# A change to a kernel

A Trainium2 kernel in raw Bass. Each change is traced through the code before it is run; then its result is given, and at the end why.

## The inputs

From the reference program:

~~~python
D_MODEL = 1024
BATCH = 1
SEQ = 512
DEPTH = 2
HEAD_DIM = 64
N_ATTN_HEADS = 8
ATTN_WIDTH = N_ATTN_HEADS * HEAD_DIM
DILATED_PATTERNS = ((128, 1), (512, 4), (2048, 16))
ROPE_THETA = 10000.0
NEG_INF = -1e30
N_DELTA_HEADS = 4
DELTA_DK = 128
DELTA_DV = 128
DELTA_K_WIDTH = N_DELTA_HEADS * DELTA_DK
DELTA_V_WIDTH = N_DELTA_HEADS * DELTA_DV
DELTA_CONV = 4
DELTA_CHUNK = 64
MIX_WIDTH = ATTN_WIDTH + DELTA_V_WIDTH
IN_COLS = 3 * ATTN_WIDTH + 2 * DELTA_K_WIDTH + 2 * DELTA_V_WIDTH + 2 * N_DELTA_HEADS
D_FF = 2816
FFN_CONV = 3
EPS = 1e-6
CHUNK = 64
POOL_WIDTH = D_MODEL // 2
POOL_WINDOWS = (2, 4, 8, 16)
N_POOL_GROUPS = len(POOL_WINDOWS)
POOL_GROUP = POOL_WIDTH // N_POOL_GROUPS
ATTN_WIDTH_2 = D_MODEL - POOL_WIDTH
N_HEADS = ATTN_WIDTH_2 // HEAD_DIM
ROPE_DIM = HEAD_DIM // 4
ROPE_THETA_2 = 500000.0
IDX_HEADS = 8
IDX_DIM = 64
IDX_ROPE_DIM = IDX_DIM // 4
TOPK_MAX = 256
Q_BLOCK = 64
D_FF_2 = 4 * D_MODEL
IN_WIDTH = sum(SPLITS)
def setup_inputs(seed=0):
    out = dict(first_inputs(seed))
    for name, value in second_inputs(seed + 1).items():
        if name != "x":
            out[name + "_2"] = value
    return out
def setup_inputs(seed=0):
    import zlib
    import numpy as np
    out = dict(_drawn_inputs(seed))
    spreads = {}
    factors = {'ffn_conv_b': 3.306,
     'g_pre_mix_2': 3.429,
     'pool_scale_2': 4.934,
     'g_post_mix_2': 4.716,
     'g_pre_ffn_2': 4.478,
     'g_post_ffn_2': 5.022}
    for name, (base, spread) in spreads.items():
        noise = np.random.default_rng([zlib.crc32(name.encode()), seed]).standard_normal(out[name].shape)
        drawn = base * np.exp(spread * noise) if base else spread * noise
        out[name] = __import__('jax').numpy.asarray(drawn.astype(out[name].dtype))
    for name, factor in factors.items():
        out[name] = (out[name] * factor).astype(out[name].dtype)
    return out
~~~

## The kernel

This version passes the check below. Parts that the changes do not touch are left out, as marked.

~~~python
from contextlib import ExitStack
import math
import numpy as np
import concourse.bass as bass
from concourse import mybir
F32 = mybir.dt.float32
F32R = mybir.dt.float32r
I32 = mybir.dt.int32
ALU = mybir.AluOpType
ACT = mybir.ActivationFunctionType
AX_X = mybir.AxisListType.X
P = 128
S = 512
# ... lines 14 to 22 left out
HN = 4
# ... lines 24 to 154 left out
class Signal:
    def __init__(self, ctx, nc, name, per, credit=0):
        self.sem = ctx.enter_context(nc.semaphore(name))
# ... lines 158 to 163 left out
def build(nc, d):
    ctx = ExitStack()
    with ctx:
        def sb(name, shape, dt, c=ctx):
            return c.enter_context(nc.sbuf_tensor(name, shape, dt))
        def signal(name, first, second, credit=0):
            return Signal(ctx, nc, name, (first, second), credit)
# ... lines 171 to 191 left out
            hidH1 = sb("hidH1", [P, NJ, S], F32R, share)
            hidL1 = sb("hidL1", [P, NJ, S], F32R, share)
        with ExitStack() as share:
            qT1 = sb("qT1", [P, 4, S], F32, share)
            kT1 = sb("kT1", [P, 4, S], F32, share)
            v1 = sb("v1", [P, NT, S], F32, share)
            dq = sb("dq", [P, HN, S], F32, share)
            dk = sb("dk", [P, HN, S], F32, share)
            dv = sb("dv", [P, HN, S], F32, share)
            kdec = sb("kdec", [P, NT, HN, P], F32, share)
            qkT = sb("qkT", [P, NT, HN, P], F32, share)
            zT = sb("zT", [P, HN, S], F32, share)
            eb = [sb(f"eb{i}", [P, HN, P], F32, share) for i in range(2)]
            ab = [sb(f"ab{i}", [P, HN, P], F32, share) for i in range(2)]
            xb = [sb(f"xb{i}", [P, HN, P], F32, share) for i in range(2)]
            xtb = [sb(f"xtb{i}", [P, HN, P], F32, share) for i in range(2)]
            mb = [sb(f"mb{i}", [P, HN, P], F32, share) for i in range(2)]
            vn = sb("vn", [P, HN, P], F32, share)
            state = sb("state", [P, HN, P], F32, share)
            gv = sb("gv", [P, 324], F32, share)
            sc1 = sb("sc1", [P, 2, S], F32, share)
            pt1 = sb("pt1", [P, 2, S], F32, share)
            st1 = sb("st1", [P, 17], F32, share)
        with ExitStack() as share:
            mT2 = sb("mT2", [P, KD, S], F32, share)
            hidH2 = sb("hidH2", [P, HCH, S], F32R, share)
            hidL2 = sb("hidL2", [P, HCH, S], F32R, share)
            relu = sb("relu", [P, 2, S], F32, share)
            sq_sum2 = sb("sq_sum2", [P, S], F32, share)
        with ExitStack() as share:
            qT2 = sb("qT2", [P, 4, S], F32, share)
            kT2 = sb("kT2", [P, 4, S], F32, share)
            v2 = sb("v2", [P, NT, S], F32, share)
            iqT = sb("iqT", [P, 4, S], F32, share)
            ikT = sb("ikT", [P, S], F32, share)
            bias2 = sb("bias2", [P, 10 * P], F32, share)
            ir = sb("ir", [P, 2, S], F32, share)
            pu = sb("pu", [P, 2, S], F32, share)
            turn2 = sb("turn2_in", [P, 2, S], F32, share)
            pdH = sb("pdH", [P, 4, S], F32R, share)
            pdL = sb("pdL", [P, 4, S], F32R, share)
            iw = sb("iw", [P, NT, 8], F32, share)
            top8 = sb("top8", [P, 3, 8], F32, share)
            sc2 = sb("sc2", [P, 2, S], F32, share)
            pt2 = sb("pt2", [P, 2, S], F32, share)
            ao2 = sb("ao2", [P, 2, P], F32, share)
            st2 = sb("st2", [P, 17], F32, share)
            rope_r2 = sb("rope_r2", [P, 2, S], F32, share)
        bank = [ctx.enter_context(nc.psum_tensor(f"bank{i}", [P, S], F32)) for i in range(8)]
        ACC = bank[0:2]
        STAT = bank[2]
        DB = bank[0:3]
        SC = bank[3:5]
        PT, OA, TRO = bank[5:8]
        OSUM, R1, WARM = bank[5], bank[6], bank[4]
        def cst(name, a=0, b=None):
            o, n = CAT[name]
            return const[:, o + a:o + (n if b is None else b)]
        def prm(w, name, a, b):
            o = (PA2 if w.b else PA1)[name][0]
            return par[:, o + a:o + b]
        def prmd(w, name, i):
            return par[:, bass.ds(i + (PA2 if w.b else PA1)[name][0], 1)]
        loaded = [signal(f"loaded{s}", 16 * U1 // 2, 16 * U2 // 2) for s in range(2)]
        w_hi = signal("w_hi", U1, U2, 2)
        w_lo = signal("w_lo", U1, U2, 2)
        unit_done = signal("unit_done", U1, U2, 2)
        acc_free = [signal(f"acc_free{b}", GROUPS[0] // 2, (GROUPS[1] + 1 - b) // 2, 1) for b in range(2)]
        piece_ready = signal("piece_ready", *PIECES)
        piece_hi = signal("piece_hi", *PIECES)
        piece_lo = signal("piece_lo", *PIECES, 2)
        sq_ready = signal("sq_ready", 44, 32)
        sq_used = signal("sq_used", 44, 32, 2)
        sq_summed = signal("sq_summed", 2, 2)
        norm_root = signal("norm_root", 2, 2)
        norm_inv = signal("norm_inv", 2, 2)
        norm_spread = signal("norm_spread", 2, 2)
        rstd_ready = signal("rstd_ready", 2, 2)
        out_root = signal("out_root", 2, 2)
        out_inv = signal("out_inv", 2, 2)
        out_spread = signal("out_spread", 2, 2)
        x_ready = signal("x_ready", 2 * KD, 2 * KD, KD)
        h_high = signal("h_high", 2 * KD, 2 * KD)
        h_low = signal("h_low", 2 * KD, 2 * KD)
        acc_scaled = signal("acc_scaled", 12 + 2 * NJ, 0)
        par_loaded = signal("par_loaded", 16, 16)
        par_in = signal("par_in", 1, 1)
        gw_hi = signal("gw_hi", 1, 1)
        gw_lo = signal("gw_lo", 1, 1)
        gates_raw = signal("gates_raw", 1, 1)
        gates_copied = signal("gates_copied", 1, 1)
        gates_done = signal("gates_done", 1, 1)
        turned = signal("turned", 12, 17)
        turn_done = signal("turn_done", 12, 17, 2)
        sc_done = signal("sc_done", 32, 32)
        sc_read = signal("sc_read", 32, 32, 2)
        nmax = signal("nmax", 32, 32)
        prob = signal("prob", 32, 32)
        pt_done = signal("pt_done", 32, 32)
        pt_copied = signal("pt_copied", 32, 32)
        pv_done = signal("pv_done", 32, 32)
        oa_read = signal("oa_read", 32, 32)
        tro_done = signal("tro_done", 16, 16)
        conv_in = signal("conv_in", 12, 0)
        dn_act = signal("dn_act", 12, 0)
        l2_copied = signal("l2_copied", 8, 0)
        l2_rstd = signal("l2_rstd", 2, 0)
        l2_done = signal("l2_done", 2, 0)
        dn_root = signal("dn_root", 1, 0)
        dn_inv = signal("dn_inv", 1, 0)
        dn_rstd = signal("dn_rstd", 4, 0)
        z_ready = signal("z_ready", 4, 0)
        gate_a = signal("gate_a", 1, 0)
        gate_b = signal("gate_b", 1, 0)
        g_ready = signal("g_ready", 1, 0)
        kd_in = signal("kd_in", 1, 0)
        kd_out = signal("kd_out", 1, 0)
        state_zero = signal("state_zero", 1, 0)
        d_done = signal("d_done", EVENTS, 0)
        d_free = [signal(f"d_free{b}", len(range(b, EVENTS, 3)), 0) for b in range(3)]
        gr_exp = signal("gr_exp", 4, 0)
        e_in = signal("e_in", 4, 0)
        e_ready = signal("e_ready", 4, 0)
        qdec_ready = signal("qdec_ready", 4, 0)
        xt_ready = signal("xt_ready", 4, 0)
        lt_ready = signal("lt_ready", 20, 0)
        glu_in = signal("glu_in", 2 * NJ, 0)
        gelu_done = signal("gelu_done", NJ, 0)
        ix_done = signal("ix_done", 0, 32)
        ix_relu = signal("ix_relu", 0, 32)
        ix_used = signal("ix_used", 0, 32, 2)
        pool_done = signal("pool_done", 0, 4)
        cos_done = signal("cos_done", 0, 13)
        rope_scaled = signal("rope_scaled", 0, 1)
        const_in = ctx.enter_context(nc.semaphore("const_in"))
        const_rest = ctx.enter_context(nc.semaphore("const_rest"))
        x_in = [ctx.enter_context(nc.semaphore(f"x_in{q}")) for q in range(4)]
        pos_in = ctx.enter_context(nc.semaphore("pos_in"))
# ... lines 330 to 335 stand in the diff
            return sq[:, 0, :].rearrange("p (h c) -> p h c", c=P) if c % 2 else state[:, :, :]
        def per_head(ap, n=P):
            return ap.unsqueeze(2).broadcast_to([P, HN, n])
        def over_heads(ap, h=HN):
            return ap.unsqueeze(1).broadcast_to([P, h, ap.shape[-1]])
        def gcol(a, b=None):
            return gv[:, a:a + 16 if b is None else b]
        BA, XA, AX, E1, EBV, SP_, BETA, G_, SM, KDI, KD_, EG, GLB, BG, EA = (
            0, 32, 48, 64, 80, 96, 112, 128, 144, 208, 224, 240, 256, 288, 304)
        def tile4(a, t):
            return gv[:, a + 4 * t:a + 4 * t + 4]
        ao1 = rstd[:, 0:2 * P].rearrange("p (m c) -> p m c", c=P)
        ATT = ((qT1, kT1, v1, sc1, pt1, ao1, st1, 0, N_ATT1), (qT2, kT2, v2, sc2, pt2, ao2, st2, 4, N_ATT2))
        MX, NMX, SUM, RS = 0, 4, 8, 12
        def bias_of(b, i):
            if b == 0:
                return cst("count", S - P * (i + 1), S)
            o = P * (i * (i + 1) // 2)
            return bias2[:, o:o + P * (i + 1)]
        def att_step(n):
            return n // 2 % 4, n // 8, n % 2
        def att_place(w, i, dst):
            f0 = ATT[w.b][7]
            return dst[:, f0:f0 + 4, i * P:i * P + P]
        def xconv(c):
            return xb[c % 2][:, :, :].rearrange("p h c -> p (h c)")
        def turn_src(b, j):
            if b == 0:
                return mb[j % 2][:, :, :].rearrange("p h c -> p (h c)")
            return turn2[:, j % 2, :]
        def turn_dst(b, j):
            if b == 0:
                return (qT1, kT1)[j // 4][:, j % 4, :]
            if j == 0:
                return ikT[:, :]
            return (iqT, qT2, kT2)[(j - 1) // 4][:, (j - 1) % 4, :]
        def l2_stat(i):
            return (kdec, qkT)[i][:, :, :, :]
        DSTAT = bank[3:7]
        def rope_r(b):
            if b == 0:
                return [ab[m][:, :, :].rearrange("p h c -> p (h c)") for m in range(2)]
            return [rope_r2[:, m, :] for m in range(2)]
        def pre_weight(w, half, k):
            return prm(w, "preff", k, k + 1) if half else par_next[:, k:k + 1]
        def angles(i):
            return kdec[:, i, :, :].rearrange("p h c -> p (h c)")
        posi = qkT[:, 0, :, :].rearrange("p h c -> p (h c)").bitcast(I32)
        def gates_place(b):
            return pu[0:8, 0, :] if b else eb[0][0:8, :, :].rearrange("p h c -> p (h c)")
        def turn_of(b, u):
            if b == 0:
# ... lines 388 to 394 left out
        block = ctx.enter_context(nc.Block())
        @block.sync
        def _(sp):
# ... lines 398 to 425 left out
        def _(pool):
# ... lines 427 to 445 left out
            def level(w, t, l):
                pool.tensor_tensor(eb[t % 2][:, :, :], ab[t % 2][:, :, :],
# ... lines 448 to 522 left out
        def _(act):
# ... lines 524 to 545 left out
            def norm(w, half):
# ... lines 547 to 555 left out
                act.activation(root[:, 0, 0:NT], STAT[:, 0:NT], ACT.Sqrt, bias=cst("eps"),
# ... lines 557 to 562 left out
                act.activation(rstd[:, :], STAT[:, :], ACT.Copy).then_inc(rstd_ready.sem, 1)
# ... lines 564 to 571 left out
            def attention(w, n):
                q, k, v, sc, pt, ao, st, _, _ = ATT[w.b]
# ... lines 574 to 613 left out
            for L in range(LAYERS):
# ... lines 615 to 651 left out
                for kind, a, k in ORDER:
# ... lines 653 to 664 left out
                    elif kind == "pre":
                        for t in (2 * a, 2 * a + 1):
# ... lines 667 to 670 left out
                            if k == 0:
                                act.activation(xtb[t % 2][:, :, :], heads(DB[e % 3][:, :]), ACT.Exp).then_inc(gr_exp.sem, 1)
                                act.wait_ge(e_in.sem, e_in.at(w, t + 1))
                                act.activation(eb[t % 2][:, :, :], eb[t % 2][:, :, :], ACT.Exp).then_inc(e_ready.sem, 1)
# ... lines 675 to 693 left out
                act.activation(root[:, 0, :], TRO[:, 0:4 * NT], ACT.Sqrt, bias=cst("eps"),
# ... lines 695 to 784 left out
        def _(dve):
# ... lines 786 to 827 left out
            def copy_gates(w):
                dve.wait_ge(gates_raw.sem, gates_raw.at(w, 1))
                dve.tensor_tensor(gates_place(w.b), TRO[0:8, :], rstd[0:8, :], ALU.mult).then_inc(gates_copied.sem, 1)
# ... lines 831 to 861 left out
            def attention(w, n):
                q, k, v, sc, pt, ao, st, _, n0 = ATT[w.b]
# ... lines 864 to 886 left out
                if n % 8 == 2 and n >= 10:
# ... lines 888 to 890 left out
                    dve.tensor_copy(piece[:, f % 2, :], TRO[:, :]).then_inc(piece_ready.sem, 1)
# ... lines 892 to 937 left out
            def delta_pre(w, t, k):
                e = ev_pre(t, k)
                psum, free = heads(DB[e % 3][:, :]), d_free[e % 3].sem
                E, A, X, XT = (r[t % 2][:, :, :] for r in (eb, ab, xb, xtb))
# ... lines 942 to 967 left out
                    dve.tensor_tensor(XT, XT, psum, ALU.subtract).then_inc(free, 1)
                elif k == 19:
                    dve.tensor_tensor(kdec[:, t, :, :], psum, per_head(tile4(KD_, t)), ALU.mult)
                    dve.tensor_tensor(A, psum, per_head(tile4(BG, t)), ALU.mult)
                    dve.drain().then_inc(free, 1)
                elif k == 20:
                    dve.tensor_tensor(E, psum, per_head(tile4(BETA, t)), ALU.mult).then_inc(free, 1)
            def delta_scan(w, c, j):
                t, p0 = c // 2, c % 2 * CH
                e = ev_scan(c, j)
                if j == 0:
                    dve.wait_ge(d_done.sem, d_done.at(w, e + 1))
                    dve.tensor_tensor(vn[p0:p0 + CH, :, :], dv[p0:p0 + CH, :, t * P:t * P + P],
                                      DB[e % 3][p0:p0 + CH, :].rearrange("p (h c) -> p h c", c=P),
                                      ALU.subtract).then_inc(d_free[e % 3].sem, 1)
                elif j == 1:
                    dve.drain()
                    dve.wait_ge(d_done.sem, d_done.at(w, e + 1))
                    for h in range(HN):
                        a = GLB + 16 * (c % 2) + 4 * t + h
                        dve.scalar_tensor_tensor(state_of(c + 1)[:, h, :], state_of(c)[:, h, :], gv[:, a:a + 1],
                                                 DB[e % 3][:, h * P:h * P + P], ALU.mult, ALU.add)
                    dve.drain().then_inc(d_free[e % 3].sem, 1)
            def delta_out(w, h):
                dve.wait_ge(dn_rstd.sem, dn_rstd.at(w, h + 1))
                dve.wait_ge(z_ready.sem, z_ready.at(w, h + 1))
                new_piece(w, N_DN1 + h)
                dve.scalar_tensor_tensor(piece[:, h % 2, :], dq[:, h, :], prm(w, "dnorm", 0, 1),
                                         DSTAT[h][:, :], ALU.mult, ALU.mult)
                dve.drain()
                dve.tensor_tensor(piece[:, h % 2, :], piece[:, h % 2, :], zT[:, h, :],
                                  ALU.mult).then_inc(piece_ready.sem, 1)
            def rope_arguments():
                R, N, T, A = (angles(i) for i in (2, 1, 0, 3))
                dve.wait_ge(pos_in, 16)
                dve.tensor_copy(T, posi)
                dve.drain()
                dve.tensor_scalar(T, T, cst("invf"), None, ALU.mult)
                dve.drain()
                dve.tensor_scalar(N, T, 1.0 / (2 * math.pi), None, ALU.mult)
                dve.drain()
                dve.tensor_scalar(N, N, 12582912.0, None, ALU.add)
                dve.drain()
                dve.tensor_scalar(N, N, -12582912.0, None, ALU.add)
                dve.drain()
                for part in TWO_PI:
                    dve.scalar_tensor_tensor(T, N, -part, T, ALU.mult, ALU.add)
                    dve.drain()
                dve.tensor_scalar(R, T, PI_BELOW, -PI_BELOW, ALU.min, ALU.max)
                dve.drain()
                dve.tensor_scalar(A, R, -1.0, None, ALU.mult)
# ... lines 1019 to 1024 stand in the diff
            for L in range(LAYERS):
                w = Where(0, L)
                dve.memset(state[:, :, :], 0.0).then_inc(state_zero.sem, 1)
                dve.wait_ge(const_rest, 16)
                norm_scales(w)
                for u in range(28):
                    if 15 <= u < 23:
                        c = u - 15
                        dve.wait_ge(sq_used.sem, sq_used.at(w, 8 + c + 1))
                        dve.tensor_copy(l2_stat(c // 4)[:, c % 4, :, :], heads(STAT[:, :])).then_inc(l2_copied.sem, 1)
                    if 12 <= u < 24:
                        unit_scaled(w, u, ACC[u % 2][:, :], acc_scaled.sem)
                    elif u >= 24:
                        unit_scaled(w, u, zT[:, u - 24, :], acc_free[u % 2].sem)
                    if 1 <= u <= 12:
                        turn_finish(w, u - 1)
                    if u == 1 and L == 0:
                        rope_arguments()
                    if u == 3:
                        copy_gates(w)
                    if 12 <= u < 24:
                        convolve(w, u - 12)
                    if u == 5:
                        delta_gates(w)
                    if u == 7:
                        delta_gates_end(w)
                for i in range(2):
                    tile = (dq, dk)[i][:, :, :]
                    dve.wait_ge(l2_rstd.sem, l2_rstd.at(w, i + 1))
                    dve.tensor_tensor(tile, tile, l2_stat(i).rearrange("p t h c -> p t (h c)"),
                                      ALU.mult).then_inc(l2_done.sem, 1)
                dve.drain()
                for kind, a, k in ORDER:
                    if kind == "att":
                        attention(w, a)
                    elif kind == "small":
                        delta_small(w)
                    elif kind == "pre":
                        delta_pre(w, 2 * a, k)
                        delta_pre(w, 2 * a + 1, k)
                    else:
                        delta_scan(w, a, k)
                dve.wait_ge(dn_root.sem, dn_root.at(w, 1))
                dve.reciprocal(root[:, 1, :], root[:, 0, :]).then_inc(dn_inv.sem, 1)
                for h in range(HN):
                    delta_out(w, h)
                sum_output(w, 0)
                residual(w, 0, "post", (w, 1))
                dve.wait_ge(rstd_ready.sem, rstd_ready.at(w, 2))
                with dve.Fori(0, NJ // 2) as i:
                    for q in range(2):
# ... lines 1076 to 1142 left out
                other = sc2[:, (g + 1) % 2, 0:win]
                dve.tensor_tensor(other, src[:, 0:win], cst("icnt", 0, win), ALU.mult)
                new_piece(w, N_PD2 + g)
                dve.scalar_tensor_tensor(piece[:, g % 2, :], src, 1.0 / win, u, ALU.mult, ALU.subtract)
                dve.drain()
                dve.tensor_tensor(piece[:, g % 2, 0:win], other, u[:, 0:win], ALU.subtract)
                dve.drain().then_inc(piece_ready.sem, 1)
            for L in range(LAYERS):
                w = Where(1, L)
                dve.wait_ge(rope_ready, 1)
                norm_scales(w)
                for u in range(21):
                    if u == 0:
                        copy_gates(w)
                    if u == 2:
                        gate_scale(w)
                    for y in IX_AT.get(u + 1, ()):
                        index_score(w, y)
                    j = turn_of(1, u)
                    if j is not None:
                        turn_finish(w, j)
                    else:
                        pool_window(w, u - POOL_U)
                    for rounds in TOP_AT.get(u, ()):
                        top_round(rounds)
                for g in range(4):
                    a = 21 + g
                    dve.wait_ge(pool_done.sem, pool_done.at(w, g + 1))
                    new_piece(w, N_PY2 + g)
                    dve.tensor_scalar(piece[:, g % 2, :], ACC[a % 2][:, :], prm(w, "pscale", g, g + 1), None,
                                      ALU.mult).then_inc(acc_free[a % 2].sem, 1)
                    dve.drain().then_inc(piece_ready.sem, 1)
                for n in range(SLOTS):
                    attention(w, n)
                    if n in TOP_STEPS:
                        top_round(TOP_STEPS[n])
                sum_output(w, 0)
                residual(w, 0, "post", (w, 1))
                dve.wait_ge(rstd_ready.sem, rstd_ready.at(w, 2))
                for c in range(FCHUNKS):
                    with dve.Fori(0, HCH // 2) as i:
                        for s in range(2):
                            bk = (33 + s) % 2
                            dve.wait_ge(unit_done.sem, unit_done.at(w, i * 2 + 30 + 32 * c + s + 1))
                            dve.wait_ge(piece_hi.sem, piece_hi.at(w, i * 2 + N_HID2 + HCH * c + s - 1))
                            dve.scalar_tensor_tensor(relu[:, s, :], ACC[bk][:, :], 0.0, rstd[:, :], ALU.max,
                                                     ALU.mult).then_inc(acc_free[bk].sem, 1)
                def add_chunk(k):
                    bk = (49 + k) % 2
                    dve.wait_ge(unit_done.sem, unit_done.at(w, 46 + 32 * (FCHUNKS - 1) + 2 * k + 2))
                    dve.tensor_tensor(mT2[:, k, :], mT2[:, k, :], ACC[bk][:, :], ALU.add).then_inc(acc_free[bk].sem, 1)
                sum_output(w, 1, add_chunk)
# ... lines 1195 to 1200 stand in the diff
                     between=(), whole=(0, 0)):
                pe.wait_ge(w_lo.sem, w_lo.at(w, 2 * i2 + s + 1))
                if first:
                    pe.wait_ge(acc_free[bk].sem, acc_free[bk].at(w, a2))
                for k in range(tiles):
                    if pieces is not None:
                        n = whole[1] if whole[0] <= k < whole[1] else k + 1
                        pe.wait_ge(piece_lo.sem, piece_lo.at(w, pieces + n))
                    c = (w0 + k) * P
                    for j, (wt, rhs) in enumerate(((wH, rhs_hi(k)), (wL, rhs_hi(k)), (wH, rhs_lo(k)))):
                        mm = pe.matmul(ACC[bk][:, :], wt[:, s, c:c + P], rhs, start=first and k == 0 and j == 0,
                                       stop=last and k == tiles - 1 and j == 2)
                    for n, small in enumerate(between):
                        if k == n + tiles - 1 - len(between):
                            small()
                if done is None:
                    return mm
                mm.then_inc(unit_done.sem, 1)
            def h_hi(k):
                return hH[:, k, :]
            def h_lo(k):
                return hL[:, k, :]
            def token_sums(out, squares, **group):
                for t in range(NT):
                    mm = pe.matmul(out(t), squares[:, t * P:t * P + P], cst("ones", 0, 1), **group)
                return mm
            def add_token_sums(bank_, squares, first, last):
                for t in range(NT):
                    mm = pe.matmul(bank_[:, t:t + 1], squares[:, t * P:t * P + P], cst("ones", 0, 1),
                                   start=first and t == 0, stop=last and t == NT - 1)
                return mm
            def spread_tokens(bank_, inv):
                for t in range(NT):
                    mm = pe.matmul(bank_[:, t * P:t * P + P], inv[:, t:t + 1].broadcast_to([P, P]), ident,
                                   start=True, stop=True)
                return mm
            def first_pair(w, i2, banks, a2, half):
                r0 = SQ_NORM[w.b][half]
                for s in range(2):
                    pe.wait_ge(w_lo.sem, w_lo.at(w, 2 * i2 + s + 1))
                    pe.wait_ge(acc_free[banks[s]].sem, acc_free[banks[s]].at(w, a2[s]))
                for k in range(KD):
                    c = k * P
                    pe.wait_ge(h_high.sem, h_high.at(w, KD * half + k + 1))
                    for s in range(2):
                        for j, wt in enumerate((wH, wL)):
                            pe.matmul(ACC[banks[s]][:, :], wt[:, s, c:c + P], hH[:, k, :], start=k == 0 and j == 0,
                                      stop=False)
                    pe.wait_ge(sq_ready.sem, sq_ready.at(w, r0 + k + 1))
                    add_token_sums(STAT, sq[:, k % 2, :], k == 0, k == KD - 1).then_inc(sq_used.sem, 1)
                for s in range(2):
                    for k in range(KD):
# ... lines 1253 to 1259 left out
            def norm_scale(w, half):
                pe.wait_ge(norm_inv.sem, norm_inv.at(w, half + 1))
                spread_tokens(STAT, rtok).then_inc(norm_spread.sem, 1)
            def output_sum(w, half):
# ... lines 1264 to 1270 left out
                keep_warm(WARM, 10)
            def l2_sum(w, c):
# ... lines 1273 to 1277 left out
                pe.matmul(STAT[:, :], cst("ones"), sq[:, c % 2, :], start=True, stop=True).then_inc(sq_used.sem, 1)
# ... lines 1279 to 1298 left out
            def narrow(w):
                pe.wait_ge(gw_lo.sem, gw_lo.at(w, 1))
                for k in range(KD):
                    for j, (a, g) in enumerate(((hH, gwH), (hH, gwL), (hL, gwH))):
                        mm = pe.matmul(TRO[0:8, :], g[:, k * 8:k * 8 + 8], a[:, k, :],
# ... lines 1304 to 1309 left out
            def keep_warm(free, n):
                for _ in range(n):
                    pe.matmul(free[:, 0:P], cst("ones"), ident, start=True, stop=True)
            def attention(w, n):
                q, k, v, sc, pt, ao, st, _, n0 = ATT[w.b]
# ... lines 1315 to 1334 left out
                    pe.wait_ge(pt_copied.sem, pt_copied.at(w, m + 1))
                    if m:
                        pe.wait_ge(oa_read.sem, oa_read.at(w, m))
                    for j in range(i + 1):
                        mm = pe.matmul(OA[:, 0:HD], pt[:, m % 2, j * P:j * P + P],
                                       v[:, j, (2 * f + h) * HD:(2 * f + h) * HD + HD], start=j == 0, stop=j == i)
                    mm.then_inc(pv_done.sem, 1)
                if n >= 4 and n % 2 == 0:
                    p = (n - 4) // 2
                    pe.wait_ge(oa_read.sem, oa_read.at(w, 2 * p + 2))
                    if p % 4 == 0 and p >= 4:
                        pe.wait_ge(piece_ready.sem, piece_ready.at(w, n0 + p // 4))
                    pe.transpose(TRO[:, p % 4 * P:p % 4 * P + P], ao[:, p % 2, :], ident).then_inc(tro_done.sem, 1)
            def start(w, e, *operands):
                latest = {}
                for x_ in (e - 3, *operands):
                    latest[x_ % 3] = max(latest.get(x_ % 3, x_), x_)
                for b_, x_ in latest.items():
                    if x_ >= 0:
                        pe.wait_ge(d_free[b_].sem, d_free[b_].at(w, x_ // 3 + 1))
                return DB[e % 3]
            def delta_small(w):
                pe.wait_ge(g_ready.sem, g_ready.at(w, 1))
                for b in range(2):
                    pe.wait_ge(acc_free[b].sem, acc_free[b].at(w, 14))
                pe.wait_ge(l2_copied.sem, l2_copied.at(w, 8))
                out = start(w, 0)
                pe.matmul(out[:, 0:16], cst("upto"), gcol(G_, G_ + 16), start=True, stop=True)
                for i, name in enumerate(("even", "odd")):
                    pe.matmul(out[i * CH:i * CH + CH, 16:32], cst(name).broadcast_to([P, CH]), gcol(G_, G_ + 16),
                              start=True, stop=True)
                    mm = pe.matmul(out[:, 32 + 16 * i:48 + 16 * i], cst(name).broadcast_to([P, P]),
                                   gcol(G_, G_ + 16), start=True, stop=True)
                mm.then_inc(d_done.sem, 1)
            def delta_pre(w, t, k):
                operands = {5: (4,), 6: (5,), 7: (5,), 18: (17, 16), 21: (20, 18), 22: (19,)}.get(k, ())
                if k in (8, 11, 14, 17):
                    operands = (k - 2,)
                elif k in (9, 12, 15, 10, 13, 16):
                    operands = ((k - 1, k - 2) if k % 3 == 0 else (k - 2, k - 3))
                e = ev_pre(t, k)
                out = start(w, e, *(ev_pre(t, o) for o in operands))
                tc = slice(t * P, t * P + P)
                LT, A, X, XT, M = (r[t % 2] for r in (eb, ab, xb, xtb, mb))
                two = {}
                if k == 0:
                    two = {h: (gv[:, G_ + 4 * t + h:G_ + 4 * t + h + 1].broadcast_to([P, P]), cst("upto")) for h in range(HN)}
                elif k == 1:
                    two = {h: (gv[:, BETA + 4 * t + h:BETA + 4 * t + h + 1].broadcast_to([P, P]), ident) for h in range(HN)}
                elif k == 2:
                    pe.wait_ge(l2_done.sem, l2_done.at(w, 2))
                    two = {h: (dk[:, h, tc], dk[:, h, tc]) for h in range(HN)}
# ... lines 1387 to 1392 stand in the diff
                    pe.wait_ge(lt_ready.sem, lt_ready.at(w, 10 * (t // 2) + 2 * (l - 1) + t % 2 + 1))
                    two = {h: (LT[:, h, :], X[:, h, :]) for h in range(HN)}
                elif k in (6, 9, 12, 15):
                    two = {h: (XT[:, h, :], M[:, h, :]) for h in range(HN)}
                elif k in (7, 10, 13, 16, 18):
                    two = {h: (M[:, h, :], XT[:, h, :]) for h in range(HN)}
                elif k == 20:
                    pe.wait_ge(dn_act.sem, dn_act.at(w, 12))
                elif k == 21:
                    two = {h: (XT[:, h, :], LT[:, h, :]) for h in range(HN)}
                elif k == 22:
                    two = {h: (A[:, h, :], XT[:, h, :]) for h in range(HN)}
                for h in range(HN):
                    o = out[:, h * P:h * P + P]
                    if h in two:
                        mm = pe.matmul(o, two[h][0], two[h][1], start=True, stop=True)
                    elif k == 4:
                        mm = pe.transpose(o, XT[:, h, :], ident)
                    else:
                        mm = pe.transpose(o, (dk if k == 19 else dv)[:, h, tc], ident)
                mm.then_inc(d_done.sem, 1)
            def delta_scan(w, c, j):
                t, p0 = c // 2, c % 2 * CH
                cc = slice(c * CH, c * CH + CH)
                e = ev_scan(c, j)
                old = state_of(c)
                if j == 0:
                    last_state = (ev_scan(c - 1, 1),) if c else ()
                    out = start(w, e, ev_pre(t, 21), ev_pre(t, 22), *last_state)
                    if c == 0:
                        pe.wait_ge(state_zero.sem, state_zero.at(w, 1))
                    for h in range(HN):
                        mm = pe.matmul(out[p0:p0 + CH, h * P:h * P + P], dk[:, h, cc], old[:, h, :],
                                       start=True, stop=True)
                elif j == 1:
                    out = start(w, e, ev_scan(c, 0))
                    for h in range(HN):
                        mm = pe.matmul(out[:, h * P:h * P + P], kdec[p0:p0 + CH, t, h, :], vn[p0:p0 + CH, h, :],
                                       start=True, stop=True)
                else:
                    out = start(w, e)
                    pe.wait_ge(qdec_ready.sem, qdec_ready.at(w, t + 1))
                    for h in range(HN):
                        o = out[:, h * CH:h * CH + CH]
                        pe.matmul(o, old[:, h, :], dq[:, h, cc], start=True, stop=False)
                        mm = pe.matmul(o, vn[p0:p0 + CH, h, :], qkT[p0:p0 + CH, t, h, p0:p0 + CH],
                                       start=False, stop=True)
                mm.then_inc(d_done.sem, 1)
            with pe.Fori(0, LAYERS) as L:
                w = Where(0, L)
                first_pair(w, 0, (0, 1), (0, 0), 0)
                pe.wait_ge(const_rest, 16)
                for u in range(1, 28):
                    if u > 1:
                        unit(w, u // 2, u % 2, u % 2, u // 2, KD, h_hi, h_lo)
                    if u == 5:
                        pe.wait_ge(gates_copied.sem, gates_copied.at(w, 1))
                    if 1 <= u <= 12:
                        turn(w, u - 1)
                    if u == 5:
                        narrow_turn(w)
                    if u == 3:
                        narrow(w)
                    if 14 <= u < 22:
                        l2_sum(w, u - 14)
                for kind, a, k in ORDER:
# ... lines 1459 to 1464 stand in the diff
                        delta_pre(w, 2 * a + 1, k)
                    else:
                        delta_scan(w, a, k)
                start(w, EVENTS, EVENTS - 2, EVENTS - 1)
                keep_warm(ACC[0], 14)
                pe.wait_ge(piece_ready.sem, piece_ready.at(w, N_ATT1 + 4))
                for h in range(HN):
                    pe.wait_ge(sq_ready.sem, sq_ready.at(w, 16 + h + 1))
                    token_sums(lambda t, h=h: TRO[:, 4 * t + h:4 * t + h + 1], sq[:, h % 2, :], start=True,
                               stop=True).then_inc(sq_used.sem, 1)
                pe.wait_ge(dn_inv.sem, dn_inv.at(w, 1))
                for h in range(HN):
                    for t in range(NT):
                        mm = pe.matmul(DSTAT[h][:, t * P:t * P + P],
                                       root[:, 1, 4 * t + h:4 * t + h + 1].broadcast_to([P, P]), ident,
                                       start=True, stop=True)
                    mm.then_inc(dn_rstd.sem, 1)
                with pe.Fori(0, KD // 2) as i:
                    for s in range(2):
                        unit(w, i + 14, s, s, i + 14, KD, h_hi, h_lo, pieces=(N_ATT1, None)[s], whole=(0, 4))
                output_sum(w, 0)
                first_pair(w, 18, (0, 1), (18, 18), 1)
                with pe.Fori(1, NJ) as i:
                    for s in range(2):
                        unit(w, i + 18, s, s, i + 18, KD, h_hi, h_lo)
                with pe.Fori(0, KD // 2) as i:
                    for m in range(2):
                        for u in range(3):
                            y = 3 * m + u
                            unit(w, i * 3 + 40 + y // 2, y % 2, m, i + 40, min(8, NJ - 8 * u),
                                 lambda k, u=u: hidH1[:, 8 * u + k, :], lambda k, u=u: hidL1[:, 8 * u + k, :],
                                 first=u == 0, last=u == 2, pieces=N_HID1 + 8 * u if m == 0 else None)
                output_sum(w, 1)
            with pe.Fori(0, LAYERS) as L:
                w = Where(1, L)
                first_pair(w, 0, (0, 1), (0, 0), 0)
                for u in range(21):
                    if u > 1:
                        unit(w, u // 2, u % 2, u % 2, u // 2, KD, h_hi, h_lo,
                             between=[lambda y=y: index_logits(w, y) for y in IX_AT.get(u, ())])
                    if u == 2:
                        pe.wait_ge(gates_copied.sem, gates_copied.at(w, 1))
                    if u and turn_of(1, u - 1) is not None:
                        turn(w, turn_of(1, u - 1))
                    if u == 0:
                        narrow(w)
                    if u == 2:
                        narrow_turn(w)
                turn(w, turn_of(1, 20))
                for g in range(4):
                    a = 21 + g
# ... lines 1516 to 1521 stand in the diff
                    attention(w, n)
                    keep_warm(STAT, 3)
                with pe.Fori(0, KD // 2) as i:
                    for s in range(2):
                        unit(w, i + 11, s, (25 + s) % 2, i + 12 + s, KD, h_hi, h_lo, pieces=(N_PY2, None)[s],
                             whole=(4, 8))
                output_sum(w, 0)
                first_pair(w, 15, (1, 0), (16, 17), 1)
                for c in range(FCHUNKS):
                    with pe.Fori(1 - c, HCH // 2) as i:
                        for s in range(2):
                            unit(w, i + 15 + 16 * c, s, (33 + s) % 2, i + 12 * c + 16 + s, KD, h_hi, h_lo)
                    with pe.Fori(0, KD // 2) as i:
                        for m in range(2):
                            for s in range(2):
                                unit(w, i * 2 + 23 + 16 * c + m, s, (49 + m) % 2, i + 12 * c + 24 + m, KD,
                                     lambda k, s=s: hidH2[:, 8 * s + k, :], lambda k, s=s: hidL2[:, 8 * s + k, :],
                                     first=s == 0, last=s == 1,
                                     pieces=N_HID2 + HCH * c + 8 * s if m == 0 else None)
                output_sum(w, 1)
def tiles(a):
    return a.reshape(a.shape[0] // P, P, a.shape[1]).transpose(1, 0, 2)
def unit_of(a):
    u = tiles(a).reshape(P, -1)
    return np.pad(u, ((0, 0), (0, KD * P - u.shape[1])))
def columns(a, order):
    return [unit_of(a[:, c * P:c * P + P]) for c in order]
def channel_cols(a):
    return a.reshape(-1, P).T
def kernel(**inputs):
    import concourse.bacc as bacc
    from concourse.bass_utils import run_bass_kernel_spmd
    z = {k: np.ascontiguousarray(v) for k, v in inputs.items()}
    interleave = [c for j in range(NJ) for c in (j, NJ + j)]
    w0, w1, par0, par1 = [], [], [], []
    for l in range(LAYERS):
        win = z["w_in"][l]
        w0 += columns(win, range(28)) + columns(z["w_out"][l], range(KD)) + columns(z["ffn_w_in"][l], interleave)
        down = z["ffn_w_out"][l]
        for m in range(KD):
            w0 += [unit_of(down[r * P:min(r + 8, NJ) * P, m * P:m * P + P]) for r in (0, 8, 16)]
        fconv = z["ffn_conv_w"][l].reshape(FCONV, 2 * NJ, P)[:, interleave]
        par0.append(np.concatenate([
            channel_cols(z["norm_pre_mix"][l]), channel_cols(z["norm_post_mix"][l]),
            channel_cols(z["norm_pre_ffn"][l]), channel_cols(z["norm_post_ffn"][l]),
            z["dn_conv_w"][l].reshape(DCONV, 12, P).transpose(2, 1, 0).reshape(P, -1),
            z["dn_norm_w"][l][:, None],
            np.broadcast_to(z["dn_a_log"][l], (P, 4)), np.broadcast_to(z["dn_dt_bias"][l], (P, 4)),
            fconv.transpose(2, 1, 0).reshape(P, -1),
            z["ffn_conv_b"][l].reshape(2 * NJ, P)[interleave].T,
            tiles(win[:, 28 * P:]).reshape(P, -1)], axis=1))
        win = z["w_in_2"][l]
# ... lines 1574 to 1602 left out
~~~

## The check

Each version is built for the chip and then run in the instruction-level simulator with its race detector on. The run must end, and the outputs must be finite and agree with the reference within bounds. A version can fail by a data race, a semaphore race, a deadlock, NaN or inf, wrong values, a read of memory that it has not written, or a refusal by the build. The simulator fills memory that was never written with NaN and refuses most reads of bytes that still belong to an earlier tile. The race detector takes semaphore waits and drains, with what follows from them, as order. Queue order serves between TensorE's matmuls and transposes, except in the row-tile case below; on another engine it does not order a compute instruction's write after an earlier compute instruction's read, whatever the distance. It also counts as data races, when nothing orders them, two engines on one PSUM bank and 32-partition quadrant, reads included; two matmuls from different row tiles of one tiling mode into one bank and quadrant; and two Pool instructions in which different Q7 cores both read or both write the same 16 partitions, the cores being counted from each operand's start partition. A wait on an engine's compute instruction covers its earlier compute instructions. Most reads of SBUF or PSUM bytes last written under another tensor's name are refused, padding included.

## Change 1, to the kernel above

~~~diff
--- before.py
+++ after.py
@@ -330,6 +330,7 @@
         rope_sin_in = ctx.enter_context(nc.semaphore("rope_sin_in"))
         rope_ready = ctx.enter_context(nc.semaphore("rope_ready"))
         stored = ctx.enter_context(nc.semaphore("stored"))
+        warm_in = ctx.enter_context(nc.semaphore("warm_in"))
         def heads(ap):
             return ap.rearrange("p (h c) -> p h c", c=P)
         def state_of(c):
@@ -1019,6 +1020,7 @@
                 dve.drain()
                 dve.tensor_tensor(A, A, R, ALU.max)
                 dve.drain().then_inc(rope_sin_in, 1)
+            dve.memset(eb[0][:, 0, :], 1.0).then_inc(warm_in, 1)
             dve.wait_ge(const_in, 16)
             dve.wait_ge(par_loaded.sem, par_loaded.at(Where(0, 0), 16))
             lows(Where(0, 0), 0)
@@ -1195,6 +1197,9 @@
                 residual(w, 1, "postff", layer_after(w))
         @block.tensor
         def _(pe):
+            pe.wait_ge(warm_in, 1)
+            for _ in range(30):
+                pe.matmul(WARM[:, 0:P], eb[0][:, 0, :], eb[0][:, 0, :], start=True, stop=True)
             pe.wait_ge(const_in, 16)
             ident = cst("ident")
             def unit(w, i2, s, bk, a2, tiles, rhs_hi, rhs_lo, first=True, last=True, pieces=None, w0=0, done=True,
@@ -1387,6 +1392,7 @@
                 elif k == 3:
                     two = {h: (dk[:, h, tc], dq[:, h, tc]) for h in range(HN)}
                 elif k == 4:
+                    keep_warm(out, 8)
                     pe.wait_ge(xt_ready.sem, xt_ready.at(w, t + 1))
                 elif k in (5, 8, 11, 14, 17):
                     l = (k - 5) // 3 + 1
@@ -1459,6 +1465,7 @@
                     if kind == "att":
                         attention(w, a)
                     elif kind == "small":
+                        keep_warm(TRO, 16)
                         delta_small(w)
                     elif kind == "pre":
                         delta_pre(w, 2 * a, k)
@@ -1516,6 +1523,8 @@
                     mm = unit(w, 10, 1, a % 2, a // 2, 1, lambda k, g=g: pdH[:, g, :], lambda k, g=g: pdL[:, g, :],
                               pieces=N_PD2 + g, w0=g, done=None)
                     mm.then_inc(pool_done.sem, 1)
+                    if g == 1:
+                        keep_warm(STAT, 24)
                 pe.wait_ge(pool_done.sem, pool_done.at(w, 4))
                 pe.nop().then_inc(unit_done.sem, 1)
                 for n in range(SLOTS):
~~~

### Trace

1. The hunks in order:
   - `warm_in`: a new semaphore.
   - DVE: `dve.memset(eb[0][:, 0, :], 1.0).then_inc(warm_in, 1)`, which writes 512 bytes per partition of `eb[0]` before the layer loops.
   - PE prologue: a wait for `warm_in` at 1, then 30 matmuls reading `eb[0][:, 0, :]` and writing columns 0..127 of `WARM` = `bank[4]`.
   - PE `delta_pre`, k == 4: 8 matmuls into `out` = `DB[e % 3]`, before the `xt_ready` wait.
   - PE, "small": 16 matmuls into `TRO` = `bank[7]`, before `delta_small`.
   - PE pool loop, g == 1: 24 matmuls into `STAT` = `bank[2]`.

2. Semaphore. `warm_in` gets one increment, outside any loop, and has one wait, for 1. The DVE memset stands before `dve.wait_ge(const_in, 16)` and needs nothing from PE, so no cycle forms. The printed semaphores stay under the 256 on the core, of which some are reserved.

3. Are the prologue operands written and legal? Both are [128,128] F32 in SBUF, and the output is 128 F32 columns, inside one bank. The memset fills all 128 partitions of exactly the bytes read, under the name `eb0`, and its increment sits on the memset itself. No constant is read, so preceding `const_in` is harmless. Closed.

4. Who overwrites `eb[0]` while PE reads it? In kind 0 the first printed writer is `copy_gates`, through `gates_place(0)` = `eb[0][0:8, ...]`. It first waits for `gates_raw`, which follows `narrow` at u == 3, behind the 30 matmuls in the PE queue. The Trainium skill's TensorE page says matmuls complete in program order, so that wait covers the warm reads. The scratch places `mb` (`turn_src`), `ab` (`rope_r`), `kdec` (`angles`) and `qkT` (`posi`) are all distinct from `eb`. The aliasing groups (`hidH1`, `mT2`, `qT2`) have their printed uses later. Memset against `copy_gates` is write after write on DVE, with the drains of `rope_arguments` between them. Closed.

5. Bank 4. Can another engine touch it during the prologue? Its printed names are `SC[1]`, `DSTAT[1]` and `WARM`, whose contents come from PE later. A consumer waiting on such a PE result waits past the prologue. Each warm matmul has `start=True, stop=True`, leaving no accumulation open. Closed.

6. k == 4. Is `out` free before `xt_ready`? `start` runs first and waits for `d_free` of event e - 3. With pairs issued (t,3), (t+1,3), (t,4), (t+1,4), even t reuses the bank of (t+1,2) and odd t that of (t-1,3), if no scan intervenes; `start` computes it from e either way. For e = 9 the target is bank 0 and the wait is for event 6, count 6 // 3 + 1 = 3. So `keep_warm` writes only an emptied bank. `xt_ready` guards the SBUF operand `XT`, which `keep_warm` does not read. The four transposes then replace all 512 columns, and `d_done` follows them. The warm product is gone before any reader is released. Closed.

7. "small". Is any reader of `TRO` still active? `copy_gates` reads `TRO[0:8, :]`, and PE waits for `gates_copied` at u == 5. The bank used by `narrow_turn` is left out. If it were `TRO`, DVE consumes the gates at u == 5 and u == 7. PE's unit 27 waits for `acc_free[1]` at 13, including unit 25, freed by DVE's `unit_scaled` after those steps. A wait on an engine's compute instruction covers its earlier compute instructions, so losing the cover of `g_ready` does no harm here.

8. Could "small" fall among attention steps holding partial output in `TRO`? Transposes begin at n = 4, and DVE copies all of `TRO` at n = 10, 18 and so on. `ORDER` is left out. `delta_small` takes event 0 and waits for both `ACC` banks at 14, the hand-over from projection to delta work, and every `pre` event follows it. An early place fits the code, and before n = 4 `TRO` holds nothing live. This is the open point; no printed line shows a conflict.

9. Pool loop. a runs 21, 22, 23, 24 in banks 1, 0, 1, 0; the warm burst follows a = 22 and goes to bank 2. ACT reads `STAT` for `rstd` before `rstd_ready`. DVE used `rstd` in `copy_gates`, and PE waited for `gates_copied` at u == 2, so the first norm is finished. The second norm has not started. The bank for index logits is left out; no printed line puts it in bank 2. The burst does not touch `ACC`, and `pool_done` increments on the real matmul `mm`. The wait for 4 still precedes the `nop`. Closed on the printed lines.

10. Forecast: no certain fault was found. The riskiest new access is `keep_warm(TRO, 16)`. Its earlier readers close through `gates_copied` and `acc_free[1]` at 13, while its place relative to n = 4 rests on the unseen `ORDER`. The k == 4 burst closes through the `d_free` wait in `start`, and the prologue through `warm_in` and `gates_raw`. The version should pass.

Verdict before the run: it passes the check (chance of passing: 87 in 100).

### Result

The version passed the check. It also gave the right result on a Trainium2 chip.

## Why change 1 passed

A near version failed with a data race:

~~~text
PsumBankConflict: PSUM bank conflict (core 0): DVE READ(bank6) and the earlier PE WRITE(bank6) both use PSUM bank 6, partitions 0-31, and nothing orders them: the earlier instruction is PE instruction #1082 and engine DVE is only synchronized with PE instructions through #1071.
Prior Instruction I-10735 :  PE Matmult out=[dt.float32@bank6_set+128:[[512, 128], [1, 128]]] in=[dt.float32@const_set:[[3104, 128], [1, 128]], dt.float32@const_set+128:[[3104, 128], [1, 128]]] start_tensor_calc=True stop_tensor_calc=True tile_size=(128, 128) tile_position=(0, 0) 
[cut]
~~~

From that version to this one:

~~~diff
--- before.py
+++ after.py
@@ -245,5 +245,4 @@
         PT, OA, TRO = bank[5:8]
         OSUM, R1, WARM = bank[5], bank[6], bank[4]
-        IDLE = bank[6][:, P:2 * P]
         def cst(name, a=0, b=None):
             o, n = CAT[name]
@@ -1394,4 +1393,5 @@
                     two = {h: (dk[:, h, tc], dq[:, h, tc]) for h in range(HN)}
                 elif k == 4:
+                    keep_warm(out, 8)
                     pe.wait_ge(xt_ready.sem, xt_ready.at(w, t + 1))
                 elif k in (5, 8, 11, 14, 17):
@@ -1466,12 +1466,9 @@
                         attention(w, a)
                     elif kind == "small":
-                        keep_warm(IDLE, 16)
+                        keep_warm(TRO, 16)
                         delta_small(w)
-                        keep_warm(IDLE, 3)
                     elif kind == "pre":
                         delta_pre(w, 2 * a, k)
                         delta_pre(w, 2 * a + 1, k)
-                        if k < 2:
-                            keep_warm(IDLE, 9)
                     else:
                         delta_scan(w, a, k)
~~~

Every burst holds only if its bank has no outstanding reader. The most exposed is `keep_warm(TRO, 16)`. In layer kind 0, `copy_gates` reads `TRO[0:8, :]`, closed at u == 5 by `pe.wait_ge(gates_copied.sem, ...)`. Later DVE work on the gates is covered by unit 27's wait on `acc_free[1]`. The burst at k == 4 writes `out`, which `start` hands over only after `d_free`, and the transposes then replace its columns.

The near version used `IDLE = bank[6][:, P:2 * P]`. But `OA` is also `bank[6]`, and attention runs interleaved through `ORDER`. The message gives the write as `bank6_set+128`, the column offset of `IDLE`, with two `const` operands as in `keep_warm`. It also gives a DVE read of bank 6. That read is likely attention's read of `OA[:, 0:HD]`; the message does not say which `keep_warm(IDLE, ...)` call it was. DVE had waited only through PE #1071, while the burst instruction was #1082. Other columns do not help: the check and the Trainium skill's PSUM page both count bank × quadrant. This version removes `IDLE`: its burst before `delta_small` goes to `TRO`, and its bursts after `delta_small` and after each `pre` step with k < 2 are dropped. The PE waits quoted order earlier reads before a burst; a later reader must wait on PE work queued behind it. `ORDER` and some consumers are left out.

The trace in hindsight. The forecast was right. Steps 6 and 7 decided it: `d_free` inside `start` for the k == 4 burst, `gates_copied` and `acc_free[1]` for `TRO`. Recounted: event 9 falls in bank 0 and waits for event 6 at count 3; a = 22 uses `ACC[0]`; the 13 earlier bank-1 units end with unit 25; full `TRO` copies start at n = 10. Step 7 rested on the unseen body of `narrow_turn`. Step 8 rested on the unseen `ORDER`, step 9 on the unseen bank of the index logits. The pass settles these three for the checker; the chip run gave the right result.

To carry over. When filler matmuls are added to keep TensorE warm, check the whole PSUM bank and quadrant for another engine's reads and writes, in both directions, since unused columns give no protection. Prefer a bank whose release the PE queue has just waited for and whose next reader waits on later PE work.
